# A change to a kernel

A Trainium2 kernel in raw Bass. Each change is traced through the code before it is run; then its result is given, and at the end why.

## The inputs

From the reference program:

~~~python
D_MODEL = 1024
BATCH = 1
SEQ = 256
DEPTH = 2
D_FF = 2816
FFN_HALF = 0.5
DN_HEAD_DIM = 128
DN_HEADS = D_MODEL // 128
DN_WIDTH = DN_HEADS * DN_HEAD_DIM
DN_CONV = 4
DN_CHUNK = 64
SB_HEAD_DIM = 128
SB_HEADS = D_MODEL // 128
SB_WIDTH = SB_HEADS * SB_HEAD_DIM
SB_BLOCK = 128
IN_SIZES = (3 * DN_WIDTH, DN_WIDTH, DN_HEADS, DN_HEADS, SB_WIDTH, SB_WIDTH, SB_WIDTH, D_MODEL, D_MODEL)
N_IN = 4 * DN_WIDTH + 2 * DN_HEADS + 3 * SB_WIDTH + 2 * D_MODEL
RMS_EPS = 1e-6
L2_EPS = 1e-6
HEAD_DIM = 64
MLA_HEADS = 6
MLA_NOPE = 64
MLA_ROPE = 32
MLA_V = 64
MLA_Q_RANK = 256
MLA_KV_RANK = 128
ROPE_THETA = 10000.0
MLA_Q_BLOCK = 128
MOBA_HEADS = 6
MOBA_BLOCK = 256
MOBA_TOPK = 3
MOBA_Q_CHUNK = 32
DIL_PATTERNS = ((128, 1), (512, 4), (2048, 16))
DIL_GROUP_HEADS = 4
DIL_HEADS = DIL_GROUP_HEADS * len(DIL_PATTERNS)
N_ALIBI = DIL_HEADS + MOBA_HEADS
N_BRANCHES = 3
NORM_EPS = 1e-6
NEG_INF = -1e30
MLA_IN = MLA_Q_RANK + MLA_KV_RANK + MLA_ROPE
MLA_OUT = MLA_HEADS * MLA_V
def setup_inputs(seed=0):
    out = dict(first_inputs(seed))
    for name, value in second_inputs(seed + 1).items():
        if name != "x":
            out[name + "_2"] = value
    return out
def setup_inputs(seed=0):
    import zlib
    import numpy as np
    out = dict(_drawn_inputs(seed))
    spreads = {}
    factors = {'ffn1_norm_2': 8.0,
     'mix_norm_2': 8.0,
     'q_norm_2': 8.0,
     'kv_norm_2': 8.0,
     'ffn2_norm_2': 8.0,
     'final_norm_2': 5.171}
    for name, (base, spread) in spreads.items():
        noise = np.random.default_rng([zlib.crc32(name.encode()), seed]).standard_normal(out[name].shape)
        drawn = base * np.exp(spread * noise) if base else spread * noise
        out[name] = jnp.asarray(drawn.astype(out[name].dtype))
    for name, factor in factors.items():
        out[name] = (out[name] * factor).astype(out[name].dtype)
    return out
~~~

## The kernel

This version passes the check below. Parts that the changes do not touch are left out, as marked.

~~~python
from contextlib import ExitStack
import numpy as np
import concourse.bass as bass
from concourse import mybir
F32 = mybir.dt.float32
F32R = mybir.dt.float32r
ACT = mybir.ActivationFunctionType
ALU = mybir.AluOpType
AX = mybir.AxisListType
ds = bass.ds
P = 128
D = 1024
KC = D // P
T = 256
NT = T // P
F = 2816
LAYERS = 2
# ... lines 18 to 24 stand in the diff
def const_table():
    j = np.arange(P)[:, None]
    i = np.arange(P)[None, :]
    parts = {
        "ident": (i == j),
# ... lines 30 to 50 left out
    at, where = 0, {}
# ... lines 52 to 74 left out
OUT1 = [("a", 256 * i) for i in range(1, 4)] + [("out", 0), ("out", 2)] + [("out_half", i) for i in range(4, 8)]
MIX2 = ([("mvr", 0), ("mvr", 1)] + [("mob", 416 + 256 * i) for i in range(3)] + [("cq", 0), ("ckv", 256)]
        + [("dilx" if i in (1, 4) else "dil", 1568 + 256 * i) for i in range(6)] + [("dv", 3104), ("uq", 0), ("kv", 0), ("dv", 3360), ("dv", 3616)]
        + [("gate", 3872 + 256 * i) for i in range(12)])
OUT2 = [("br", 256 * i) for i in range(4)] + [("out", 0), ("out", 2), ("out", 4)] + [("out_half", 6), ("out_half", 7)]
# ... lines 80 to 108 stand in the diff
        loads0 = [a + LAYERS * b for a, b in zip(loads0, loads)]
    return out
def in_layer(block_plan, k, layer):
    phases, n, loads, base0, loads0 = block_plan
    p = phases[k]
    return Phase(layer * n + (base0 + p.base), [layer * loads[s] + (loads0[s] + p.loads[s]) for s in range(RING)],
                 p.items, p.before)
def build(nc, a, consts_dram, out_dram):
    where = const_table()[1]
    ncol = max(b for _, b in where.values())
    with ExitStack() as ctx:
        top = [(nc.sbuf_base + 63) // 64 * 64]
        def put(name, shape, dt=F32, at=None):
            here = top[0] if at is None else at
            t = nc.alloc_sbuf_tensor_at(name, [P] + shape, dt, offset=here)
            size = 4 * int(np.prod(shape))
            if at is None:
                top[0] = (here + size + 63) // 64 * 64
            assert here + size <= nc.sbuf_usable_end, (name, here + size, nc.sbuf_usable_end)
            return t
# ... lines 129 to 137 left out
        rstd = put("rstd", [NT])
# ... lines 139 to 144 left out
        raw = [put(f"raw{s}", [ITEM]) for s in range(RING)]
        w_hi = [put(f"w_hi{s}", [ITEM], F32R) for s in range(RING)]
        w_lo = [put(f"w_lo{s}", [ITEM], F32R) for s in range(RING)]
        xn_at = top[0]
        xn_hi = put("xn_hi", [KC, T], F32R)
# ... lines 150 to 161 stand in the diff
        pair = [b[:, :].rearrange("p (c t) -> p c t", c=2) for b in bank]
        def sem(name):
            return ctx.enter_context(nc.semaphore(name))
        s_const = sem("identity_loaded")
# ... lines 166 to 177 left out
        s_xT = sem("x_transposed")
# ... lines 179 to 181 left out
        loaded = [sem(f"slot{s}_loaded") for s in range(RING)]
        s_hi = sem("item_hi")
        s_lo = sem("item_lo")
# ... lines 185 to 187 left out
        s_used = sem("item_used")
        s_down = sem("way_down")
        s_x = sem("x_updated")
        s_sq = sem("squares")
        s_base = sem("mean_square_part")
        s_root = sem("root_ready")
        s_rstd = sem("rstd_ready")
        s_xhi = sem("normed_hi")
# ... lines 196 to 201 stand in the diff
        s_hlo = sem("hidden_lo")
        s_y = sem("out_ready")
        s_yact = sem("out_ready_act")
        s_stored = sem("stored")
        first = [FFN_LIST, MIX1, OUT1, FFN_LIST]
        second = [FFN_LIST, MIX2, OUT2, FFN_LIST]
        plans = plan(first, second)
# ... lines 209 to 215 left out
        b4 = [b[:, :].rearrange("p (h n) -> p h n", h=4) for b in bank]
        def tok(c):
            return slice(P * c, P * c + P)
# ... lines 219 to 222 left out
        def rows(w):
            return w.rearrange("(k p) n -> p k n", p=P)
        def cols(w, at, n=256):
            return rows(w)[:, :, at:at + n] if isinstance(at, int) else rows(w)[:, :, ds(at, n)]
        def slot_view(t, k, n):
            return t[:, 0:k * n].rearrange("p (k n) -> p k n", k=k)
        def bring(sp, slot, dst, src, free=None):
            sp.lower_val(src.offset * 4)
            if free is not None:
                sp.wait_ge(s_lo, free)
            sp.dma_start(dst, src).then_inc(loaded[slot], 16)
# ... lines 234 to 240 left out
        def split_hi(act, p, j):
            slot, kind = j % RING, p.items[j][0]
            act.wait_ge(loaded[slot], p.loaded(j))
            act.wait_ge(s_used, p.freed(j))
            act.activation(in_order(kind, slot, w_hi), as_loaded(kind, slot), ACT.Copy).then_inc(s_hi, 1)
        def split_lo(dve, p, j):
            slot, kind = j % RING, p.items[j][0]
            dve.wait_ge(s_hi, p.base + (j + 1))
            dve.tensor_tensor(in_order(kind, slot, w_lo), as_loaded(kind, slot),
                              in_order(kind, slot, w_hi).bitcast(F32), ALU.subtract).then_inc(s_lo, 1)
# ... lines 251 to 256 left out
        def product(pe, out, a_hi, a_lo, b_hi, b_lo, start, stop, check=False):
            pe.matmul(out, a_hi, b_hi, start=start, stop=False, skip_group_check=check)
            pe.matmul(out, a_hi, b_lo, start=False, stop=False, skip_group_check=check)
            return pe.matmul(out, a_lo, b_hi, start=False, stop=stop, skip_group_check=check)
        def first_tokens(pe, p, q):
            n = width(p.items[0][0]) // 4
            for t in range(NT):
                for j in range(2):
# ... lines 265 to 267 left out
                    hi, lo = slot_view(w_hi[j], 4, n), slot_view(w_lo[j], 4, n)
# ... lines 269 to 276 left out
                    if t == 1:
                        mm.then_inc(s_used, 1)
        def features(pe, slot, out, in_hi, in_lo, k=KC, n=256, off=0, m=P):
            hi = slot_view(w_hi[slot][:, off:off + k * n], k, n)
            lo = slot_view(w_lo[slot][:, off:off + k * n], k, n)
# ... lines 282 to 286 left out
        def by_tiles(pe, p, j, out, in_hi, in_lo, ready, count):
            slot = j % RING
            pe.wait_ge(s_lo, p.base + (j + 1 + START))
            hi, lo = slot_view(w_hi[slot], KC, 256), slot_view(w_lo[slot], KC, 256)
            for kc in range(KC):
                if kc % 2 == 0:
                    pe.wait_ge(ready, count + (kc // 2 + 1))
# ... lines 294 to 296 left out
            mm.then_inc(s_used, 1)
        def tokens(pe, slot, out, in_hi, in_lo, k=KC, n=256, off=0):
            hi = slot_view(w_hi[slot][:, off:off + k * n], k, n)
            lo = slot_view(w_lo[slot][:, off:off + k * n], k, n)
# ... lines 301 to 305 left out
        def half(n):
            return slice(512 * n, 512 * n + 512)
# ... lines 308 to 311 left out
        def bring_rows(sp, t):
            sp.dma_start(x[:, t, half(0)], a["x"].rearrange("b (t p) d -> p (b t) d", p=P)[:, t, half(0)]
                         ).then_inc(s_xpart[t], 16)
        def bring_right(sp):
            sp.dma_start(x[:, :, half(1)], a["x"].rearrange("b (t p) d -> p (b t) d", p=P)[:, :, half(1)]
                         ).then_inc(s_xpart[2], 16)
        def spread_gain_pe(pe, n):
            pe.wait_ge(s_gain_row, 16)
            pe.matmul(bank[4 + n][:, :], one_row[0:1, :], gain[0:1, half(n)], start=True,
# ... lines 321 to 327 stand in the diff
            if c < 3:
                dve.wait_ge(s_down, 3 * (q - 1) + (c + 1))
            else:
                dve.wait_ge(s_used, done)
            dve.scalar_tensor_tensor(out=x[:, t, half(n)], in0=bank[2 * t + n][:, :], scalar=scale,
                                     in1=x[:, t, half(n)], op0=ALU.mult, op1=ALU.add).then_inc(s_x, 1)
            dve.drain()
        def first_x_dve(dve, q, c, order, done, scale):
            if c < 3:
                dve.wait_ge(s_xpart[c], 16)
            dve.memset(spare[:, START + c:START + c + 1], 0.0).then_inc(s_x, 1)
        def gain_dve(dve, q, c, order):
# ... lines 340 to 345 left out
            dve.tensor_tensor(xg[:, c, :], x[:, t, half(n)], spread, ALU.mult).then_inc(s_xg, 1)
        def low_dve(dve, q, c, order):
            src, hi, lo = turned_x(order, c)
            dve.wait_ge(s_xhi, 4 * q + (c + 1))
            dve.tensor_tensor(lo, src, hi.bitcast(F32), ALU.subtract).then_inc(s_xlo, 1)
        def high_act(act, q, c, order):
            src, hi, _ = turned_x(order, c)
            act.wait_ge(s_xT, 4 * q + (c + 1))
            act.activation(hi, src, ACT.Copy).then_inc(s_xhi, 1)
        def square_act(act, q, t, updates):
            act.wait_ge(s_x, 4 * q + updates)
            act.activation(squared[:, t, :], x[:, t, :], ACT.Square, accum_out=squares[:, t:t + 1])
            act.drain()
        def root_act(act, t):
            act.activation(root[:, t], squares[:, t], ACT.Sqrt, bias=eps_col[:, 0:1],
                           scale=1.0 / D).then_inc(s_root, 1)
        def turn_pe(pe, q, c, order):
# ... lines 363 to 366 left out
            mm.then_inc(s_xT, 1)
# ... lines 368 to 519 left out
        def token_root_act(act, q, t):
            act.wait_ge(s_base, NT * (q // 3) + (t + 1))
            act.activation(root[:, t:t + 1], squares[:, 2 * t + 1:2 * t + 2], ACT.Sqrt, bias=mean_square[:, t:t + 1],
                           scale=1.0 / D).then_inc(s_root, 1)
# ... lines 524 to 541 left out
        def mean_square_dve(dve, q, t):
            dve.wait_ge(s_sq, mixers(q) + (2 * t + 1))
            dve.tensor_scalar(mean_square[:, t:t + 1], squares[:, 2 * t:2 * t + 1], 1.0 / D, EPS, ALU.mult,
                              ALU.add).then_inc(s_base, 1)
        def scaled_gain_dve(dve, q, t):
# ... lines 547 to 550 left out
            dve.drain()
            for n in range(2):
                dve.scalar_tensor_tensor(out=xg[:, 2 * t + n, :], in0=x[:, t, half(n)], scalar=rstd[:, t:t + 1],
                                         in1=gain[:, half(n)], op0=ALU.mult, op1=ALU.mult).then_inc(s_xg, 1)
        def to_mixer_dve(dve, q, p, update, low_of_rows):
# ... lines 556 to 566 left out
            split_lo_half(dve, p, 1, 1, s_lo)
# ... lines 568 to 570 left out
            low_dve(dve, q, 3, BY_ROWS)
            split_lo(dve, p, 2)
            if q == 1:
                vecs_dve(dve)
# ... lines 575 to 587 stand in the diff
                    sp.dma_start(dst[:, k, 0, :], cols(gate_w, gate_at)[:, k, :]).then_inc(signal, 16)
                    sp.dma_start(dst[:, k, 1, :], cols(up_w, up_at)[:, k, :]).then_inc(signal, 16)
                    if signal is s_first:
# ... lines 591 to 799 stand in the diff
        def out_pe(pe, p, j0, ready, count, sizes):
            first = [sum(sizes[:i]) for i in range(len(sizes))]
            last = len(sizes) - 1
            def part(i, kk, t, n):
                slot = (j0 + i) % RING
                hi, lo = slot_view(w_hi[slot], sizes[i], D), slot_view(w_lo[slot], sizes[i], D)
                kc = first[i] + kk
                return product(pe, bank[2 * t + n][:, :], xn_hi[:, kc, tok(t)], xn_lo[:, kc, tok(t)],
                               hi[:, kk, half(n)], lo[:, kk, half(n)], kc == 0, kc == KC - 1, True)
            def item(i):
                pe.wait_ge(s_lo, p.base + (j0 + i + 1 + START))
                pe.wait_ge(ready, count + (first[i] // 2 + 1))
            for i in range(last - 1):
# ... lines 813 to 817 left out
                mm.then_inc(s_used, 1)
            def finish(pe, c, order):
                t, n = order[c]
                for i in (last - 1, last):
# ... lines 822 to 825 left out
                    if c == 3:
                        mm.then_inc(s_used, 1)
# ... lines 828 to 907 left out
        s_blk = sem("blocks_loaded")
# ... lines 909 to 955 left out
        def read_by(j):
            if KINDS1[j] in BY_DVE:
                return s_readv, READ_DVE, sum(k in BY_DVE for k in KINDS1[:j + 1])
            if KINDS1[j] in BY_CONV:
                return s_conv, 12, sum(k in BY_CONV for k in KINDS1[:j + 1])
            return s_read, READ_ACT, sum(k not in BY_DVE + BY_CONV for k in KINDS1[:j + 1])
        def wait_read(engine, l, j):
            signal, per_layer, count = read_by(j)
# ... lines 964 to 970 stand in the diff
                    bring(sp, j % RING, dst, src, free)
                    free = None
        def out_rows(w, slot, kc, n):
            return [(slot_view(slot, n, D), rows(w)[:, kc:kc + n, :])]
        def mixer1_sp(sp, pm, po, l):
# ... lines 976 to 986 left out
            def before(j):
# ... lines 988 to 1074 left out
        def turn_kq_pe(pe, l, n):
            src = (kT, qT)[n // 4]
# ... lines 1077 to 1702 left out
        S = put("scores", [3, 384], at=shared + 79872)
# ... lines 1704 to 2216 left out
        block = ctx.enter_context(nc.Block())
# ... lines 2218 to 2361 left out
~~~

## The check

Each version is built for the chip and then run in the instruction-level simulator with its race detector on. The run must end, and the outputs must be finite and agree with the reference within bounds. A version can fail by a data race, a semaphore race, a deadlock, NaN or inf, wrong values, a read of memory that it has not written, or a refusal by the build. The simulator fills memory that was never written with NaN and refuses most reads of bytes that still belong to an earlier tile.

## Change 1, to the kernel above

~~~diff
--- before.py
+++ after.py
@@ -18,7 +18,7 @@
 UNITS = F // 256
 ITEM = 2048
 RING = 3
-FFN_ITEMS = 3 * UNITS
+HIDDEN_SLOTS = 4
 EPS = 1e-6
 NEG = -1e30
 HEADS = 8
@@ -80,29 +80,66 @@
 def width(kind):
     return {"ba": KC * 16, "mvr": 4 * 416, "ckv": KC * 128, "uq": 2 * 576, "kv": 768, "out_half": D}.get(kind, ITEM)
 def copies(kind):
-    return {"gu": 2, "mvr": 2, "br": 3}.get(kind, 1)
+    return {"g0": 2, "g1": 2, "b11": 2, "b21": 2, "mvr": 2, "br": 3}.get(kind, 1)
 START = RING
+UNIT_PLAN = (("one", 0), ("one", 1), ("two", 2), ("one", 4), ("two", 5), ("one", 7), ("two", 8), ("one", 10))
+ONES = [u for kind, u in UNIT_PLAN if kind == "one"]
+TWOS = [u for kind, u in UNIT_PLAN if kind == "two"]
+def ffn_items():
+    out, behind = [], []
+    for kind, u in UNIT_PLAN:
+        downs = [("dn", w) for w in behind]
+        if kind == "one":
+            out += [("g0", u), ("g1", u)] + downs
+            behind = [u]
+        else:
+            out += [("b11", u)] + downs + [(k, u) for k in ("b21", "t1", "t2", "b22", "t3", "t4")]
+            behind = [u, u + 1]
+    return out + [("dn", w) for w in behind]
+FFN_LIST = ffn_items()
+FFN_ITEMS = len(FFN_LIST)
+FFN_AT = {item: j for j, item in enumerate(FFN_LIST)}
+LOADED_ALONE = ("b22", "t1", "t2", "t3", "t4")
+def split_slots(items):
+    if items is FFN_LIST:
+        return [0, 1, 2, 0, 1] + [(3, 2, 0, 1)[(j - 5) % 4] for j in range(5, len(items))]
+    return [j % RING for j in range(len(items))]
+def raw_slots(items):
+    out, n = [], 0
+    for kind, _ in items:
+        out.append(None if kind in LOADED_ALONE else n % RING)
+        n += kind not in LOADED_ALONE
+    return out
 class Phase:
     def __init__(self, base, loads, items, before):
         self.base, self.loads, self.items, self.before = base, list(loads), items, before
+        self.slots, self.raws = split_slots(items), raw_slots(items)
+    def former(self, j, of):
+        now, then = of(self.items), of(self.before)
+        for i in range(j - 1, -1, -1):
+            if now[i] == now[j]:
+                return i
+        return max((i for i in range(len(then)) if then[i] == now[j]), default=len(then) - 1) - len(then)
     def freed(self, j):
-        if not isinstance(j, int) or j >= RING:
-            return self.base + (j - 2 + START)
-        former = max(i for i in range(self.before) if i % RING == j)
-        return self.base + (former + 1 - self.before + START)
+        return max(self.base + (self.former(j, split_slots) + 1 + START), 1)
+    def raw_freed(self, j):
+        i = self.former(j, raw_slots)
+        if i >= 0 and self.items[i][0] == "b21":
+            i = self.items.index(("b22", self.items[i][1]))
+        return self.base + (i + 1 + START)
     def loaded(self, j):
-        s = j % RING
-        return 16 * (self.loads[s] + sum(copies(self.items[i][0]) for i in range(s, j + 1, RING)))
+        s = self.raws[j]
+        return 16 * (self.loads[s] + sum(copies(self.items[i][0]) for i in range(j + 1) if self.raws[i] == s))
     def after(self):
-        return [self.loads[s] + sum(copies(k) for k, _ in self.items[s::RING]) for s in range(RING)]
-FFN_LIST = [("gu", 0)] * 4 + [("dn", 0)] + [("gu", 0), ("gu", 0), ("dn", 0)] * (UNITS - 2) + [("dn", 0)]
+        return [self.loads[s] + sum(copies(k) for (k, _), at in zip(self.items, self.raws) if at == s)
+                for s in range(RING)]
 def plan(first, second):
     out = []
     base0, loads0 = 0, [0] * RING
     for lists in (first, second):
         base, loads, phases = 0, [0] * RING, []
         for k, items in enumerate(lists):
-            phases.append(Phase(base, loads, items, len(lists[k - 1])))
+            phases.append(Phase(base, loads, items, lists[k - 1]))
             loads, base = phases[-1].after(), base + len(items)
         out.append((phases, base, loads, base0, loads0))
         base0 += LAYERS * base
@@ -150,12 +187,21 @@
         xn_lo = put("xn_lo", [KC, T], F32R)
         shared = top[0]
         gate_act = put("gate_act", [NT, 256], at=shared)
-        hidden = put("hidden", [NT, 256], at=shared + 2048)
-        hid_hi = [put(f"hid_hi{u}", [2, T], F32R, at=shared + 4096 + 2048 * u) for u in range(2)]
-        hid_lo = [put(f"hid_lo{u}", [2, T], F32R, at=shared + 8192 + 2048 * u) for u in range(2)]
-        xg = put("x_gained", [4, 512], at=shared + 12288)
-        squared = put("x_squared", [NT, D], at=shared + 20480)
-        vrows = put("vrows", [4, P], at=shared + 28672)
+        hidden = [put(f"hidden{u}", [NT, 256], at=shared + 2048 + 2048 * u) for u in range(2)]
+        hid_hi = [put(f"hid_hi{u}", [2, T], F32R, at=shared + 6144 + 2048 * u) for u in range(2)]
+        hid_lo = [put(f"hid_lo{u}", [2, T], F32R, at=shared + 10240 + 2048 * u) for u in range(2)]
+        vrows = put("vrows", [4, P], at=shared + 14336)
+        mix_hi = [put(f"x_mixed{i}_hi", [4, P], F32R, at=shared + 16384 + 2048 * i) for i in range(4)]
+        mix_lo = [put(f"x_mixed{i}_lo", [4, P], F32R, at=shared + 24576 + 2048 * i) for i in range(4)]
+        p1, p5, u2, u3 = (put(name, [512], at=shared + 32768 + 2048 * i)
+                          for i, name in enumerate(("product1", "product5", "sum2", "sum3")))
+        b12, b22, t14, t2 = (put(name, [ITEM], at=shared + 40960 + 8192 * i)
+                             for i, name in enumerate(("block12", "block22", "sum_t1_t4", "sum_t2")))
+        w_hi.append(put("w_hi3", [ITEM], F32R, at=shared + 73728))
+        w_lo.append(put("w_lo3", [ITEM], F32R, at=shared + 81920))
+        xg = put("x_gained", [4, 512], at=shared + 57344)
+        squared = put("x_squared", [NT, D], at=shared + 65536)
+        mixed = [put(f"x_mixed{i}", [4, P], at=shared + 65536 + 2048 * i) for i in range(4)]
         C = {k: consts[:, lo:hi] for k, (lo, hi) in where.items()}
         ident, ones = C["ident"], C["ones"]
         bank = [ctx.enter_context(nc.psum_tensor(f"bank{b}", [P, 512], F32)) for b in range(8)]
@@ -196,6 +242,15 @@
         s_xlo = sem("normed_lo")
         s_gact = sem("gate_activated")
         s_gu = sem("gate_up_first_tokens")
+        s_block12 = sem("block12_loaded")
+        s_block22 = sem("block22_loaded")
+        s_sums = sem("weight_sums")
+        s_copied = sem("products_copied")
+        s_outs = sem("outputs_summed")
+        s_xcopy = sem("x_block_copied")
+        s_xsum = sem("x_blocks_mixed")
+        s_xsumhi = sem("x_mixed_hi")
+        s_xsumlo = sem("x_mixed_lo")
         s_hid = [sem(f"hidden_ready{t}") for t in range(NT)]
         s_hT = sem("hidden_transposed")
         s_hhi = sem("hidden_hi")
@@ -321,7 +376,7 @@
                       stop=True).then_inc(s_gain_spread, 1)
         def bring_gain(sp, p, row):
             sp.lower_val(row.offset * 4)
-            sp.wait_ge(s_lo, p.freed(0))
+            sp.wait_ge(s_lo, p.raw_freed(0))
             sp.dma_start(gain[:, :], row.partition_broadcast(P)).then_inc(s_gain, 16)
         def update_dve(dve, q, c, order, done, scale):
             t, n = order[c]
@@ -575,13 +630,27 @@
         def ffn_sp(sp, p, f, gain_row, gate_w, gate_at, up_w, up_at, down_w):
             if f:
                 bring_gain(sp, p, gain_row)
-            def gate_up(slot, u, h, j):
-                dst = raw[slot][:, :].rearrange("p (k s n) -> p k s n", k=4, s=2)
-                k = slice(4 * h, 4 * h + 4)
-                bring(sp, slot, dst[:, :, 0, :], cols(gate_w, u * 256 + gate_at)[:, k, :], p.freed(j))
-                bring(sp, slot, dst[:, :, 1, :], cols(up_w, u * 256 + up_at)[:, k, :])
-            def way_down(slot, u, j):
-                bring(sp, slot, slot_view(raw[slot], 2, D), rows(down_w)[:, ds(u * 2, 2), :], p.freed(j))
+            def block(dst, k, u, free, done):
+                at = dst[:, :].rearrange("p (k s n) -> p k s n", k=4, s=2)
+                k = slice(4 * k, 4 * k + 4)
+                sp.lower_val(gate_w.offset * 4)
+                sp.wait_ge(s_lo, free)
+                sp.dma_start(at[:, :, 0, :], cols(gate_w, u * 256 + gate_at)[:, k, :]).then_inc(done, 16)
+                sp.dma_start(at[:, :, 1, :], cols(up_w, u * 256 + up_at)[:, k, :]).then_inc(done, 16)
+            def gate_up(kind, u, h):
+                j = FFN_AT[kind, u]
+                block(raw[p.raws[j]], h, u, p.raw_freed(j), loaded[p.raws[j]])
+            def way_down(u):
+                j = FFN_AT["dn", u]
+                bring(sp, p.raws[j], slot_view(raw[p.raws[j]], 2, D), rows(down_w)[:, 2 * u:2 * u + 2, :], p.raw_freed(j))
+            def other_blocks(u):
+                former = u - 3
+                if former in TWOS:
+                    free12, free22 = FFN_AT["t3", former], FFN_AT["b22", former]
+                else:
+                    free12 = free22 = FFN_AT["g1", 1]
+                block(b12, 0, u + 1, p.base + (free12 + 1 + START), s_block12)
+                block(b22, 1, u + 1, p.base + (free22 + 1 + START), s_block22)
             if f == 0:
                 dst = raw[0][:, :].rearrange("p (k s n) -> p k s n", k=4, s=2)
                 for k, signal in ((slice(0, 2), s_first), (slice(2, 4), loaded[0])):
@@ -591,209 +660,415 @@
                         bring_rows(sp, 1)
                 bring_right(sp)
             else:
-                gate_up(0, 0, 0, 0)
-            gate_up(1, 0, 1, 1)
-            with sp.Fori(1, UNITS, 1) as u:
-                gate_up(2, u, 0, u * 3 - 1)
-                gate_up(0, u, 1, u * 3)
-                way_down(1, u - 1, u * 3 + 1)
-            way_down(2, UNITS - 1, FFN_ITEMS - 1)
+                gate_up("g0", 0, 0)
+            gate_up("g1", 0, 1)
+            behind = [0]
+            for kind, u in UNIT_PLAN[1:]:
+                if kind == "one":
+                    gate_up("g0", u, 0)
+                    gate_up("g1", u, 1)
+                    way_down(behind[0])
+                    if u + 1 in TWOS:
+                        other_blocks(u + 1)
+                    if len(behind) > 1:
+                        way_down(behind[1])
+                    behind = [u]
+                else:
+                    gate_up("b11", u, 0)
+                    way_down(behind[0])
+                    gate_up("b21", u, 1)
+                    behind = [u, u + 1]
+            way_down(UNITS - 1)
         def by_rows(f):
             return f % 2 == 0
         def turned_before(f):
             return f * UNITS + (f + 1) // 2
         def gate_bank(u):
-            return 6 if isinstance(u, int) and u == 0 else 4
+            return 6 if u == 0 else 4
+        HIDE_ORDER = [at for kind, u in UNIT_PLAN
+                      for at in ([(u, 0), (u, 1)] if kind == "one" else [(u, 0), (u + 1, 0), (u + 1, 1), (u, 1)])]
+        def gate_done(f, u, t):
+            return f * UNITS * 2 + HIDE_ORDER.index((u, t)) + 1
+        def hide_done(f, u, t):
+            return f * UNITS + [v for v, tt in HIDE_ORDER if tt == t].index(u) + 1
+        COPIES = ("p1", "p5")
+        SUMS = ("t1", "t2", "t3", "t4")
+        OUTS = ("u2", "c12", "u3", "c22", "c21")
+        MIXED = (0, 2, 1, 3)
+        def count(kinds, f, u, kind):
+            return len(kinds) * (len(TWOS) * f + TWOS.index(u)) + (kinds.index(kind) + 1)
+        def mixed_count(f, i):
+            return 4 * f + MIXED.index(i) + 1
         def ffn_pe(pe, p, q, f):
             early, rows_first, h0 = f == 0, by_rows(f), turned_before(f)
             in_halves = early or behind_mixer(q)
-            def gate_up(u, h, t, j, slot, first):
-                if first:
-                    pe.wait_ge(s_xlo, 4 * q + (2 * h + t + 1))
-                elif h == 0 and not (isinstance(u, int) and u == 1):
-                    pe.wait_ge(s_hid[t], f * UNITS + u)
-                hi, lo = slot_view(w_hi[slot], 4, 512), slot_view(w_lo[slot], 4, 512)
-                for k in range(4):
-                    if in_halves and first and t == 0 and k == 2:
-                        pe.wait_ge(s_lo, p.base + (j + 1 + START))
-                    mm = product(pe, bank[(6 if first else 4) + t][:, :], xn_hi[:, 4 * h + k, tok(t)], xn_lo[:, 4 * h + k, tok(t)],
-                                 hi[:, k, :], lo[:, k, :], h == 0 and k == 0, h == 1 and k == 3)
-                if t == 1:
-                    mm.then_inc(s_used, 1)
-                elif h == 1:
-                    mm.then_inc(s_gu, 1)
-            def both(u, h, j, slot, first=False):
+            def item(kind, u):
+                j = FFN_AT[kind, u]
+                pe.wait_ge(s_lo, p.base + (j + 1 + START))
+                return p.slots[j]
+            def bank_free(u, t):
+                kind, before = UNIT_PLAN[UNIT_PLAN.index(("one", u)) - 1] if ("one", u) in UNIT_PLAN else ("one", u - 1)
+                if kind == "two":
+                    pe.wait_ge(s_outs, count(OUTS, f, before, ("u3", "c21")[t]))
+                elif before:
+                    pe.wait_ge(s_hid[t], hide_done(f, before, t))
+            def both(u, h, first=False):
+                j = FFN_AT[("g0", "g1")[h], u]
+                slot = p.slots[j]
                 if early and first:
                     pe.wait_ge((s_first_lo, s_second_half)[h], 1)
                 elif in_halves and first:
                     pe.wait_ge(s_late_lo, 2 * (q // 3) + h + 1)
                 else:
                     pe.wait_ge(s_lo, p.base + (j + 1 + START))
+                hi, lo = slot_view(w_hi[slot], 4, 512), slot_view(w_lo[slot], 4, 512)
                 for t in range(NT):
-                    gate_up(u, h, t, j, slot, first)
+                    if first:
+                        pe.wait_ge(s_xlo, 4 * q + (2 * h + t + 1))
+                    elif h == 0:
+                        bank_free(u, t)
+                    for k in range(4):
+                        if in_halves and first and t == 0 and k == 2:
+                            pe.wait_ge(s_lo, p.base + (j + 1 + START))
+                        mm = product(pe, bank[gate_bank(u) + t][:, :], xn_hi[:, 4 * h + k, tok(t)],
+                                     xn_lo[:, 4 * h + k, tok(t)], hi[:, k, :], lo[:, k, :], h == 0 and k == 0,
+                                     h == 1 and k == 3)
+                    if t == 1:
+                        mm.then_inc(s_used, 1)
+                    elif h == 1:
+                        mm.then_inc(s_gu, 1)
                     if first and h == 0 and t == 0:
                         turn_pe(pe, q, 2, BY_HALVES)
                     if first and h == 0 and t == in_halves:
                         turn_pe(pe, q, 3, BY_HALVES)
-            def turn_hidden(u, par, some=(0, 1)):
+            def block_product(kind, u, b, left_hi, left_lo, start):
+                slot = item(kind, u)
+                hi, lo = slot_view(w_hi[slot], 4, 512), slot_view(w_lo[slot], 4, 512)
+                for k in range(4):
+                    mm = product(pe, bank[b][:, :], left_hi(k), left_lo(k), hi[:, k, :], lo[:, k, :], start and k == 0,
+                                 k == 3, True)
+                mm.then_inc(s_used, 1)
+            def x_block(t, h):
+                return (lambda k: xn_hi[:, 4 * h + k, tok(t)]), (lambda k: xn_lo[:, 4 * h + k, tok(t)])
+            def x_mixed(i):
+                pe.wait_ge(s_xsumlo, mixed_count(f, i))
+                return (lambda k: mix_hi[i][:, k, :]), (lambda k: mix_lo[i][:, k, :])
+            def turn_hidden(u, some=(0, 1)):
+                par = u % 2
                 for t in some:
-                    pe.wait_ge(s_hid[t], f * UNITS + (u + 1))
+                    pe.wait_ge(s_hid[t], hide_done(f, u, t))
                 for kk in range(2):
                     for t in some:
                         mm = pe.transpose(bank[6 + par][:, 256 * kk + P * t:256 * kk + P * t + P],
-                                          hidden[:, t, P * kk:P * kk + P], ident)
+                                          hidden[par][:, t, P * kk:P * kk + P], ident)
                 mm.then_inc(s_hT, 1)
-            def down(kk, t, n, slot, par, start, stop):
+            def down(u, kk, t, n, stop):
+                slot, par = p.slots[FFN_AT["dn", u]], u % 2
                 hi, lo = slot_view(w_hi[slot], 2, D), slot_view(w_lo[slot], 2, D)
                 return product(pe, bank[2 * t + n][:, :], hid_hi[par][:, kk, tok(t)], hid_lo[par][:, kk, tok(t)],
-                               hi[:, kk, half(n)], lo[:, kk, half(n)], start, stop, True)
-            def down_half(kk, slot, par, start=False):
+                               hi[:, kk, half(n)], lo[:, kk, half(n)], u == 0 and kk == 0, stop, True)
+            def down_half(u, kk):
+                if kk == 0:
+                    pe.wait_ge(s_hlo, h0 + u + 1)
+                    item("dn", u)
                 for t in range(NT):
                     for n in range(2):
-                        mm = down(kk, t, n, slot, par, start, False)
-                return mm
-            def unit(u, par, start=False):
-                both(u, 0, u * 3 - 1, 2)
-                if start:
-                    turn_hidden(0, 0)
-                both(u, 1, u * 3, 0)
-                pe.wait_ge(s_hlo, u + h0)
-                pe.wait_ge(s_lo, p.base + (u * 3 + (2 + START)))
-                down_half(0, 1, 1 - par, start)
-                turn_hidden(u, par)
-                down_half(1, 1, 1 - par).then_inc(s_used, 1)
-            def last_by_rows(u):
-                both(u, 0, u * 3 - 1, 2)
-                both(u, 1, u * 3, 0)
-                turn_hidden(u, 0, (0,))
-                pe.wait_ge(s_hlo, h0 + u)
-                pe.wait_ge(s_lo, p.base + (u * 3 + (2 + START)))
+                        mm = down(u, kk, t, n, False)
+                if kk == 1:
+                    mm.then_inc(s_used, 1)
+            def one(u, behind):
+                both(u, 0)
+                if u == 1:
+                    turn_hidden(0)
+                    pe.wait_ge(s_xsum, 4 * f + 4)
+                if len(behind) == 2:
+                    turn_hidden(behind[0])
+                    turn_hidden(behind[1])
+                both(u, 1)
+                if len(behind) == 2:
+                    down_half(behind[0], 0)
+                    down_half(behind[0], 1)
+                if u == UNITS - 1 and rows_first:
+                    last_by_rows(behind[-1])
+                    return
+                down_half(behind[-1], 0)
+                turn_hidden(u)
+                down_half(behind[-1], 1)
+            def two(u, behind):
+                pe.wait_ge(s_hid[0], hide_done(f, behind, 0))
+                block_product("b11", u, 4, *x_block(0, 0), True)
+                down_half(behind, 0)
+                down_half(behind, 1)
+                pe.wait_ge(s_copied, count(COPIES, f, u, "p1"))
+                block_product("b21", u, 4, *x_block(0, 1), False)
+                pe.wait_ge(s_hid[1], hide_done(f, behind, 1))
+                block_product("t1", u, 5, *x_mixed(0), True)
+                pe.wait_ge(s_hid[0], hide_done(f, u, 0))
+                block_product("t2", u, 4, *x_mixed(1), True)
+                pe.wait_ge(s_copied, count(COPIES, f, u, "p5"))
+                block_product("b22", u, 5, *x_mixed(3), False)
+                pe.wait_ge(s_outs, count(OUTS, f, u, "u2"))
+                block_product("t3", u, 4, *x_mixed(2), False)
+                pe.wait_ge(s_outs, count(OUTS, f, u, "c12"))
+                block_product("t4", u, 5, *x_block(1, 1), True)
+            def last_by_rows(behind):
+                turn_hidden(UNITS - 1, (0,))
+                pe.wait_ge(s_hlo, h0 + behind + 1)
+                item("dn", behind)
                 for kk in range(2):
                     for n in range(2):
-                        down(kk, 0, n, 1, 1, False, False)
-                pe.wait_ge(s_hlo, h0 + u + 1)
-                turn_hidden(u, 0, (1,))
+                        down(behind, kk, 0, n, False)
+                pe.wait_ge(s_hlo, h0 + UNITS)
+                turn_hidden(UNITS - 1, (1,))
             def finish_by_rows(pe, c, order, between):
                 t, n = order[c]
                 if c == 0:
-                    pe.wait_ge(s_lo, p.base + (FFN_ITEMS + START))
+                    item("dn", UNITS - 1)
                 if c == 2:
                     for kk in range(2):
                         for m in range(2):
-                            mm = down(kk, t, m, 1, 1, False, False)
+                            mm = down(UNITS - 2, kk, t, m, False)
                     mm.then_inc(s_used, 1)
                     pe.wait_ge(s_hlo, h0 + UNITS + 1)
                 if c == 3:
                     between()
                 for kk in range(2):
-                    mm = down(kk, t, n, 2, 0, False, kk == 1)
+                    mm = down(UNITS - 1, kk, t, n, kk == 1)
                 mm.then_inc(s_down if c < 3 else s_used, 1)
             def finish(pe, c, order):
                 if c == 0:
                     pe.wait_ge(s_hlo, h0 + UNITS)
-                    pe.wait_ge(s_lo, p.base + (FFN_ITEMS + START))
+                    item("dn", UNITS - 1)
                 t, n = order[c]
                 for kk in range(2):
-                    mm = down(kk, t, n, 2, 0, False, kk == 1)
+                    mm = down(UNITS - 1, kk, t, n, kk == 1)
                 mm.then_inc(s_down if c < 3 else s_used, 1)
-            both(0, 0, 0, 0, True)
-            both(0, 1, 1, 1, True)
-            unit(1, 1, True)
-            unit(2, 0)
-            with pe.Fori(3, UNITS - 2 if rows_first else UNITS, 2) as u:
-                unit(u, 1)
-                unit(u + 1, 0)
-            if rows_first:
-                unit(UNITS - 2, 1)
-                last_by_rows(UNITS - 1)
-                return finish_by_rows
-            return finish
+            both(0, 0, True)
+            both(0, 1, True)
+            behind = [0]
+            for kind, u in UNIT_PLAN[1:]:
+                if kind == "one":
+                    one(u, behind)
+                    behind = [u]
+                else:
+                    two(u, behind[0])
+                    behind = [u, u + 1]
+            return finish_by_rows if rows_first else finish
         def ffn_act(act, p, q, f):
+            h0 = turned_before(f)
+            def hi(kind, u):
+                j = FFN_AT[kind, u]
+                if kind in LOADED_ALONE:
+                    src = {"t1": t14, "t2": t2, "b22": b22, "t3": b12, "t4": t14}[kind]
+                    if kind == "b22":
+                        act.wait_ge(s_block22, 32 * (len(TWOS) * f + TWOS.index(u) + 1))
+                    else:
+                        act.wait_ge(s_sums, count(SUMS, f, u, kind))
+                else:
+                    src = raw[p.raws[j]]
+                    act.wait_ge(loaded[p.raws[j]], p.loaded(j))
+                act.wait_ge(s_used, p.freed(j))
+                act.activation(w_hi[p.slots[j]][:, :], src[:, :], ACT.Copy).then_inc(s_hi, 1)
+            def gate(u, t, src, dst):
+                act.activation(dst, src, ACT.Silu, scale=rstd[:, t:t + 1]).then_inc(s_gact, 1)
             def gates(u):
-                for t in range(NT):
-                    if t == 0:
-                        act.wait_ge(s_gu, f * UNITS + (u + 1))
-                    else:
-                        act.wait_ge(s_used, p.base + ((1 if isinstance(u, int) and u == 0 else u * 3) + (1 + START)))
-                    act.activation(gate_act[:, t, :], bank[gate_bank(u) + t][:, 0:256], ACT.Silu,
-                                   scale=rstd[:, t:t + 1]).then_inc(s_gact, 1)
-            h0 = turned_before(f)
-            def hi_hidden(u, par):
-                act.wait_ge(s_hT, u + (h0 + 1))
+                act.wait_ge(s_gu, f * len(ONES) + ONES.index(u) + 1)
+                gate(u, 0, bank[gate_bank(u)][:, 0:256], gate_act[:, 0, :])
+                act.wait_ge(s_used, p.base + (FFN_AT["g1", u] + 1 + START))
+                gate(u, 1, bank[gate_bank(u) + 1][:, 0:256], gate_act[:, 1, :])
+            def hi_hidden(u):
+                par = u % 2
+                act.wait_ge(s_hT, h0 + u + 1)
                 act.activation(hid_hi[par][:, :, :], pair[6 + par], ACT.Copy).then_inc(s_hhi, 1)
             def hi_hidden_rows(t):
                 act.wait_ge(s_hT, h0 + UNITS + t)
                 act.activation(hid_hi[0][:, :, tok(t)], pair[6][:, :, tok(t)], ACT.Copy).then_inc(s_hhi, 1)
-            def next_hi(j, slot, n_loaded):
-                act.wait_ge(loaded[slot], n_loaded)
-                act.wait_ge(s_used, p.freed(j))
-                act.activation(w_hi[slot][:, :], raw[slot][:, :], ACT.Copy).then_inc(s_hi, 1)
-            L = p.loads
-            next_hi(3, 0, (L[0] + 4) * 16)
+            def copy_product(kind, u, after, dst, b):
+                act.wait_ge(s_used, p.base + (FFN_AT[after, u] + 1 + START))
+                act.activation(dst[:, :], bank[b][:, :], ACT.Copy).then_inc(s_copied, 1)
+            def mixed_hi(i):
+                act.wait_ge(s_xsum, mixed_count(f, i))
+                act.activation(mix_hi[i][:, :, :], mixed[i][:, :, :], ACT.Copy).then_inc(s_xsumhi, 1)
+            def one(u, behind, then):
+                for w in behind:
+                    hi_hidden(w)
+                if then is None:
+                    hi("dn", u)
+                elif then == "two":
+                    hi("b11", u + 1)
+                gates(u)
+                if then == "two":
+                    hi("dn", u)
+                    hi("b21", u + 1)
+                    hi_hidden(u)
+                    hi("t1", u + 1)
+                elif by_rows(f):
+                    hi_hidden_rows(0)
+                else:
+                    hi_hidden(u)
+            def two(u):
+                copy_product("p1", u, "b11", p1, 4)
+                hi("t2", u)
+                act.wait_ge(s_used, p.base + (FFN_AT["b21", u] + 1 + START))
+                gate(u, 0, bank[4][:, 0:256], gate_act[:, 0, :])
+                hi("b22", u)
+                hi("t3", u)
+                copy_product("p5", u, "t1", p5, 5)
+                hi("t4", u)
+                hi("g0", u + 2)
+                act.wait_ge(s_outs, count(OUTS, f, u, "c12"))
+                gate(u + 1, 0, u2[:, 0:256], u2[:, 0:256])
+                hi("g1", u + 2)
+                act.wait_ge(s_outs, count(OUTS, f, u, "c22"))
+                gate(u + 1, 1, p5[:, 0:256], p5[:, 0:256])
+                hi("dn", u)
+                act.wait_ge(s_outs, count(OUTS, f, u, "c21"))
+                gate(u, 1, u3[:, 0:256], u3[:, 0:256])
+                hi("dn", u + 1)
+            act.wait_ge(s_xlo, 4 * q + 4)
+            act.activation(p1[:, :], bank[2][:, :], ACT.Copy).then_inc(s_xcopy, 1)
+            hi("g1", 1)
             act.wait_ge(s_rstd, 1 + 2 * (q // 3) + (q % 3) // 2)
             gates(0)
-            next_hi(4, 1, (L[1] + 3) * 16)
-            hi_hidden(0, 0)
-            def unit(u, par, last=False):
-                if not last:
-                    next_hi(u * 3 + 2, 2, (L[2] + (u + 1) * 2) * 16)
+            hi("dn", 0)
+            for i in MIXED:
+                mixed_hi(i)
+            hi_hidden(0)
+            for (before, _), (kind, u), (then, _) in zip(UNIT_PLAN, UNIT_PLAN[1:], UNIT_PLAN[2:] + ((None, 0),)):
+                if kind == "one":
+                    one(u, (u - 2, u - 1) if before == "two" else (), then)
                 else:
-                    next_hi(FFN_ITEMS - 1, 2, (L[2] + 2 * UNITS - 1) * 16)
-                gates(u)
-                if not last:
-                    next_hi(u * 3 + 3, 0, (L[0] + (u + 2) * 2) * 16)
-                if last and by_rows(f):
-                    hi_hidden_rows(0)
-                else:
-                    hi_hidden(u, par)
-                if not last:
-                    next_hi(u * 3 + 4, 1, (L[1] + (u + 3)) * 16)
-            with act.Fori(1, UNITS - 2, 2) as u:
-                unit(u, 1)
-                unit(u + 1, 0)
-            unit(UNITS - 2, 1)
-            unit(UNITS - 1, 0, True)
+                    two(u)
             return hi_hidden_rows
         def ffn_dve(dve, p, q, f):
-            def lo(j, slot):
+            h0 = turned_before(f)
+            def lo(kind, u):
+                j = FFN_AT[kind, u]
+                if kind in LOADED_ALONE:
+                    src = {"t1": t14, "t2": t2, "b22": b22, "t3": b12, "t4": t14}[kind]
+                else:
+                    src = raw[p.raws[j]]
                 dve.wait_ge(s_hi, p.base + (j + 1))
-                dve.tensor_tensor(w_lo[slot][:, :], raw[slot][:, :], w_hi[slot][:, :].bitcast(F32),
+                dve.tensor_tensor(w_lo[p.slots[j]][:, :], src[:, :], w_hi[p.slots[j]][:, :].bitcast(F32),
                                   ALU.subtract).then_inc(s_lo, 1)
-            def hide(u, t):
-                dve.wait_ge(s_gact, (f * UNITS + u) * 2 + (t + 1))
-                dve.scalar_tensor_tensor(out=hidden[:, t, :], in0=bank[gate_bank(u) + t][:, 256:512], scalar=rstd[:, t:t + 1],
-                                         in1=gate_act[:, t, :], op0=ALU.mult, op1=ALU.mult).then_inc(s_hid[t], 1)
-            h0 = turned_before(f)
+            def hide(u, t, up, gate):
+                dve.wait_ge(s_gact, gate_done(f, u, t))
+                dve.scalar_tensor_tensor(out=hidden[u % 2][:, t, :], in0=up, scalar=rstd[:, t:t + 1], in1=gate,
+                                         op0=ALU.mult, op1=ALU.mult).then_inc(s_hid[t], 1)
+            def hide_from_bank(u, t):
+                hide(u, t, bank[gate_bank(u) + t][:, 256:512], gate_act[:, t, :])
             def lo_hidden_rows(t):
                 dve.wait_ge(s_hhi, h0 + UNITS + t)
                 dve.tensor_tensor(hid_lo[0][:, :, tok(t)], pair[6][:, :, tok(t)], hid_hi[0][:, :, tok(t)].bitcast(F32),
                                   ALU.subtract).then_inc(s_hlo, 1)
-            def lo_hidden(u, par):
-                dve.wait_ge(s_hhi, u + (h0 + 1))
+            def lo_hidden(u):
+                par = u % 2
+                dve.wait_ge(s_hhi, h0 + u + 1)
                 dve.tensor_tensor(hid_lo[par][:, :, :], pair[6 + par], hid_hi[par][:, :, :].bitcast(F32),
                                   ALU.subtract).then_inc(s_hlo, 1)
-            def unit(u, par, last=False):
-                lo(u * 3 + 2, 2)
-                hide(u, 0)
-                hide(u, 1)
-                if not last:
-                    lo(u * 3 + 3, 0)
-                if last and by_rows(f):
+            def blocks_loaded(u):
+                return 32 * (len(TWOS) * f + TWOS.index(u) + 1)
+            def low_done(kind, u):
+                dve.wait_ge(s_lo, p.base + (FFN_AT[kind, u] + 1 + START))
+            def sum_t1(u):
+                j = FFN_AT["b11", u]
+                if u - 3 in TWOS:
+                    low_done("t4", u - 3)
+                dve.wait_ge(s_block12, blocks_loaded(u))
+                dve.wait_ge(loaded[p.raws[j]], p.loaded(j))
+                dve.tensor_tensor(t14[:, :], b12[:, :], raw[p.raws[j]][:, :], ALU.subtract).then_inc(s_sums, 1)
+            def sum_t2(u):
+                dve.wait_ge(s_block22, blocks_loaded(u))
+                dve.wait_ge(s_sums, count(SUMS, f, u, "t1"))
+                if u - 3 in TWOS:
+                    low_done("t2", u - 3)
+                dve.tensor_tensor(t2[:, :], b22[:, :], t14[:, :], ALU.subtract).then_inc(s_sums, 1)
+            def sum_t3(u):
+                dve.tensor_tensor(b12[:, :], b22[:, :], b12[:, :], ALU.subtract).then_inc(s_sums, 1)
+            def sum_t4(u):
+                j = FFN_AT["b21", u]
+                dve.wait_ge(s_sums, count(SUMS, f, u, "t2"))
+                low_done("t1", u)
+                dve.tensor_tensor(t14[:, :], t2[:, :], raw[p.raws[j]][:, :], ALU.subtract).then_inc(s_sums, 1)
+            def used(kind, u):
+                dve.wait_ge(s_used, p.base + (FFN_AT[kind, u] + 1 + START))
+            def mix(i, in0, in1, op):
+                dve.tensor_tensor(mixed[i][:, :, :], in0, in1, op).then_inc(s_xsum, 1)
+            def mixed_lo(i):
+                dve.wait_ge(s_xsumhi, mixed_count(f, i))
+                dve.tensor_tensor(mix_lo[i][:, :, :], mixed[i][:, :, :], mix_hi[i][:, :, :].bitcast(F32),
+                                  ALU.subtract).then_inc(s_xsumlo, 1)
+            def mix_x():
+                x21 = p1[:, :].rearrange("p (k t) -> p k t", k=4)
+                dve.wait_ge(s_xcopy, f + 1)
+                mix(0, b4[3], x21, ALU.add)
+                mix(2, b4[0], x21, ALU.subtract)
+                dve.wait_ge(s_xsum, mixed_count(f, 0))
+                mix(1, mixed[0][:, :, :], b4[0], ALU.subtract)
+                dve.drain()
+                mix(3, b4[1], mixed[1][:, :, :], ALU.subtract)
+            def one(u, behind, then):
+                if len(behind) == 2:
+                    lo_hidden(behind[0])
+                    lo("dn", behind[1])
+                    lo_hidden(behind[1])
+                if then is None:
+                    lo("dn", u)
+                else:
+                    sum_t1(u + 1)
+                    lo("b11", u + 1)
+                hide_from_bank(u, 0)
+                hide_from_bank(u, 1)
+                if then == "two":
+                    lo("dn", u)
+                    sum_t2(u + 1)
+                    lo_hidden(u)
+                    lo("b21", u + 1)
+                    sum_t3(u + 1)
+                    lo("t1", u + 1)
+                elif by_rows(f):
                     lo_hidden_rows(0)
                 else:
-                    lo_hidden(u, par)
-                if not last:
-                    lo(u * 3 + 4, 1)
-            lo(3, 0)
-            hide(0, 0)
-            hide(0, 1)
-            lo(4, 1)
-            lo_hidden(0, 0)
-            with dve.Fori(1, UNITS - 2, 2) as u:
-                unit(u, 1)
-                unit(u + 1, 0)
-            unit(UNITS - 2, 1)
-            unit(UNITS - 1, 0, True)
+                    lo_hidden(u)
+            def two(u):
+                lo("t2", u)
+                sum_t4(u)
+                hide(u, 0, bank[4][:, 256:512], gate_act[:, 0, :])
+                lo("b22", u)
+                lo("t3", u)
+                used("t2", u)
+                dve.wait_ge(s_copied, count(COPIES, f, u, "p1"))
+                dve.tensor_tensor(u2[:, :], bank[4][:, :], p1[:, :], ALU.add).then_inc(s_outs, 1)
+                lo("t4", u)
+                used("b22", u)
+                dve.wait_ge(s_outs, count(OUTS, f, u, "u2"))
+                dve.tensor_tensor(u2[:, :], bank[5][:, :], u2[:, :], ALU.add).then_inc(s_outs, 1)
+                lo("g0", u + 2)
+                used("t3", u)
+                dve.tensor_tensor(u3[:, :], bank[4][:, :], p1[:, :], ALU.add).then_inc(s_outs, 1)
+                dve.wait_ge(s_copied, count(COPIES, f, u, "p5"))
+                dve.wait_ge(s_outs, count(OUTS, f, u, "u3"))
+                dve.tensor_tensor(p5[:, :], p5[:, :], u3[:, :], ALU.add).then_inc(s_outs, 1)
+                used("t4", u)
+                dve.tensor_tensor(u3[:, :], u3[:, :], bank[5][:, :], ALU.subtract).then_inc(s_outs, 1)
+                lo("g1", u + 2)
+                hide(u + 1, 0, u2[:, 256:512], u2[:, 0:256])
+                hide(u + 1, 1, p5[:, 256:512], p5[:, 0:256])
+                hide(u, 1, u3[:, 256:512], u3[:, 0:256])
+                lo("dn", u)
+            lo("g1", 1)
+            hide_from_bank(0, 0)
+            hide_from_bank(0, 1)
+            mix_x()
+            lo("dn", 0)
+            for i in MIXED:
+                mixed_lo(i)
+            lo_hidden(0)
+            for (before, _), (kind, u), (then, _) in zip(UNIT_PLAN, UNIT_PLAN[1:], UNIT_PLAN[2:] + ((None, 0),)):
+                if kind == "one":
+                    one(u, (u - 2, u - 1) if before == "two" else (u - 1,), then)
+                else:
+                    two(u)
             def update(dve, q, c, order):
                 update_dve(dve, q, c, order, p.base + (FFN_ITEMS + START), 0.5)
             return update, lo_hidden_rows
@@ -964,7 +1239,7 @@
             engine.wait_ge(signal, l * per_layer + count)
         def bring_phase(sp, p, parts, before=None):
             for j, (kind, arg) in enumerate(p.items):
-                free = p.freed(j)
+                free = p.raw_freed(j)
                 if before is not None:
                     before(j)
                 for dst, src in parts(kind, arg, raw[j % RING]):
~~~

### Trace

1. The diff in order.
   - Constants: `FFN_ITEMS` is derived from a list, with item kinds g0, g1, b11, b21, t1–t4, b22 and dn. `split_slots` gives the w_hi/w_lo slots (a fourth is added) and `raw_slots` the three raw slots. `freed`, `loaded` and `after` are rewritten, and `raw_freed` is new.
   - SBUF: `hidden` is doubled. New are `mix_hi/lo`, p1, p5, u2, u3, b12, b22, t14, t2 and w_hi3/w_lo3. `xg`, `squared` and `vrows` move, and `mixed` shares bytes with `squared` and t2.
   - Nine semaphores. `bring_gain` and `bring_phase` use `raw_freed`.
   - `ffn_sp`, `ffn_pe`, `ffn_act` and `ffn_dve` are unrolled, with seven-product unit pairs in banks 4 and 5.

2. Item list by hand. 0,1: g0,g1 of unit 0. 2,3: unit 1. 4: dn0. 5: b11. 6: dn1. 7: b21. 8: t1. 9: t2. 10: b22. 11: t3. 12: t4. 13,14: unit 4. 15,16: dn2, dn3. The pattern repeats to 41: dn10, so there are 42 items. ACT `hi` calls from item 3 run 3, 4, 5 (`one`), 6, 7, 8, then `two` gives 9–16. DVE `lo` matches: `lo("dn",u)` closes `two` at 15 and the next `one` opens with 16. The PE's `s_used` increments also come in item order. Every base + j count therefore means its own item.

3. Slots. Items 0–4 use 0,1,2,0,1; from 5 on, 3,2,0,1 cyclically. Item 9 is slot 3 after item 5; 12 is slot 1 after 8; 16 is slot 1 after 12; 41 is slot 3 after 37. At base 0, slot 2's former is 38−42 = −4, giving 0, which `max(...,1)` raises to 1. After an OUT list, which lacks slot 3, the default gives −1, so item 5 waits for base+3, the whole earlier phase. That covers w_hi3 in the shared region.

4. Raw slots. Items 0–7 use 0,1,2,0,1,2,0,1; then 13→2, 14→0, 15→1, 16→2, 17→0; finally 39→0, 40→1, 41→2. Could b21's raw bytes be replaced before `sum_t4` reads them? `raw_freed` replaces b21 with the b22 item, and DVE runs `sum_t4(u)` before `lo("b22", u)`. VectorE is strict FIFO by the Trainium skill's TensorE page, so the later `s_lo` covers it. `loaded` counts two copies for g0, g1, b11 and b21, matching the two DMAs of `block`.

5. Is the algebra right? With A11, A12, A21, A22 as token tile by half, `mixed` 0,1,2,3 are A21+A22, that minus A11, A11−A21, and A12 minus the second. Weights give T1=B12−B11, T2=B22−T1, T3=B22−B12, T4=T2−B21. Bank 4 holds P1, is copied to p1, then P1+P2, the (u,0) output. Bank 5 holds P5, is copied, then P5+P3. Bank 4 becomes P6, u2=P1+P6, then P6+P7. c12=u2+P5+P3, u3=P1+P6+P7, c22=u3+P5, c21=u3−P4. These are the Winograd outputs, given bank 2t+n for a transposed block; `turned_x` is left out, while `update_dve` uses that numbering.

6. Bank hazards. b21 waits for the p1 copy, t2 for `hide(u,0)`, b22 for the p5 copy, t3 for `u2`, t4 for `c12`. The next unit waits for `u3` on bank 4 and `c21` on bank 5. Middle trip u=4: `bank_free` finds ("two",2) and asks s_outs 3 and 5 at f=0, exactly those readers. Banks 0–3 are read by `mix_x`, and PE waits `s_xsum` 4f+4 before any down product. No two engines are left unordered on a bank.

7. Same-engine reads after writes, which the VectorE page says DRAIN does not protect. `mix(1)` waits `s_xsum` 4f+1; `mix(3)` follows a drain. `sum_t2` waits t1, `sum_t4` waits t2, c12 waits u2, c22 waits u3, and c21 follows that wait. Hides read u2, p5 and u3 through `s_gact`, which follows `s_outs`. Each hole is filled.

8. Overlays. t14 at 57344 is `xg`: `sum_t1(2)` comes after `s_xcopy`, which follows all four `s_xlo`, so the transposes have read it. t2 at 65536 is `mixed`: `sum_t2` follows all `mixed_lo`, each waiting for ACT's copy. `squared` is drained on ACT before `s_xcopy`. b12's first DMA waits item 3's `s_lo`; later ones wait t3 and b22 of the former pair. What the mixer phases put at shared+16384 to 90112, and when, is in omitted lines.

9. Hidden buffers. `hide(4,0)` overwrites hidden[0]: its gate needs `s_gu` from PE after `turn_hidden(2)`. `hid_hi[0]` for unit 4 follows down(2), because `turn_hidden(4)` is issued after it. p5 for pair 5 is overwritten only after t1, before which PE waited `s_hid[1]` of unit 4, later than `hide(3,1)`. From unit 2 on, `turn_hidden` rewrites banks 6 and 7 only after the `s_hlo` of two units before.

10. Is there a cycle in a pair? ACT's order is p1, t2, gate, b22, t3, p5, t4, g0, and so on. `hi("t4")` needs t1 used; t1 needs only its lo and the behind hide. `hi("g0")` needs t2 used, which needs `hide(u,0)`, placed on DVE before `lo("b22")`. DVE's wait for t4 used needs only `lo("t4")` and c12, both earlier. SP's `way_down(2)` waits `lo("b22",2)` and nothing behind it is needed for that. In the next `one`, `lo_hidden(2)` needs `turn_hidden(2)`, after g0 whose lo is done. The queues advance.

11. Last trip. `hi("dn",10)` waits item 37 used, before gates(10), and PE issues it independently. `last_by_rows(9)` waits h0+10, then h0+11 for the row half; `finish_by_rows` supplies dn9's and dn10's increments, reaching 45 for `update_dve`. `hide_done(2,1)` = 4 in order 0,1,3,2, and the hides follow that order.

12. Legality. Each DVE sum has at most one PSUM input and SBUF output; products are 512 wide, one bank. Shared now ends at +90112 at least; the unprinted allocations prevent a full sum, and scores already sat at 79872.

13. Forecast: the printed lines leave no fault standing. The riskiest new access is `sum_t4` reading b21's raw slot, closed by the b22 substitution in `raw_freed`. What remains open is the mixer's use of the enlarged shared region and the space total. A pass is expected.

Verdict before the run: it passes the check (chance of passing: 73 in 100).

### Result

The version passed the check.

## Why change 1 passed

A near version failed with a data race:

~~~text
PsumBankConflict: PSUM bank conflict (core 0): Activation READ(bank2) and the earlier DVE READ(bank2) both use PSUM bank 2, partitions 0-31, and nothing orders them: the earlier instruction is DVE instruction #582 and engine Activation is only synchronized with DVE instructions through #581.
Prior Instruction I-23059 : DVE TensorTensor wait:S[normed_hi]>=14 out=[dt.float32r@xn_lo_74_set+128:[[2048, 128], [256, 4], [1, 128]]] in=[dt.float32@bank2_set:[[512, 128], [1, 512]], dt.float32@xn_hi_73_set+128:[[2048, 128], [256, 4], [1, 128]]] op=AluOpType.subtract  update:S[normed_lo]++1
[cut]
~~~

From that version to this one:

~~~diff
--- before.py
+++ after.py
@@ -926,5 +926,5 @@
                 gate(u, 1, u3[:, 0:256], u3[:, 0:256])
                 hi("dn", u + 1)
-            act.wait_ge(s_xT, 4 * q + 4)
+            act.wait_ge(s_xlo, 4 * q + 4)
             act.activation(p1[:, :], bank[2][:, :], ACT.Copy).then_inc(s_xcopy, 1)
             hi("g1", 1)
~~~

The easiest place to break is the new ScalarE read of bank 2 in `ffn_act`, `act.activation(p1[:, :], bank[2][:, :], ACT.Copy)`. VectorE reads the same bank in `low_dve`, which subtracts `hi` from the transposed x and increments `s_xlo`.

The rule comes from the message, and the PSUM page of the Trainium skill agrees: two engines may not use one bank and quadrant at once, even when both only read.

The near version waited `act.wait_ge(s_xT, 4 * q + 4)`. That says the transposes are written, and at q = 3 it does not cover VectorE's read of bank 2. Its message names the pair: the Activation read of bank 2 against DVE #582, with Activation synchronized only through #581. #582 waits for normed_hi>=14, which `4 * q + (c + 1)` gives at q = 3, c = 1.

The passing line, `act.wait_ge(s_xlo, 4 * q + 4)`, needs 16 at q = 3, so all four `low_dve` reads of that phase, #582 among them, have completed before the copy. `mix_x` reads banks 3, 0 and 1 only and starts after `s_xcopy`. PE starts the down products only after `pe.wait_ge(s_xsum, 4 * f + 4)`.

On a chip. No chip run of this version is shown, and a pass in the simulator leaves that open.

The trace in hindsight. The forecast was right, but the deciding bank was not examined. Step 8 came nearest: "`s_xcopy`, which follows all four `s_xlo`" is the protecting fact, used there only for the bytes of `xg`.

Step 6 is false in "Banks 0–3 are read by `mix_x`": it reads banks 3, 0 and 1, and ScalarE reads bank 2, so its closing claim skipped the one contested bank.

Step 10 is false in "t1 needs only its lo and the behind hide": `x_mixed(0)` also waits on `s_xsumlo`, which is met earlier.

Steps 5, 8 and 12 rested partly on left-out lines: `turned_x`, the mixer's use of shared bytes, and the space total. The pass settles those three for the build and the simulator.

To carry over. When a change adds a second engine's read of a PSUM bank, check that its wait covers completion of the other engine's last read there, not just the write that filled the bank.
